# A change to a kernel

A Trainium2 kernel in raw Bass. Each change is traced through the code before it is run; then its result is given, and at the end why.

## The inputs

From the reference program:

~~~python
D_MODEL = 1024
BATCH = 1
SEQ = 512
DEPTH = 1
N_META = 16
CHUNK = 64
PAD_FRONT = (-N_META) % CHUNK
CONV_W = 4
RMS_EPS = 1e-6
L2_EPS = 1e-6
LB_FLOOR = 1e-30
A_HEADS = 4
A_DK = 128
A_DV = 128
B_HEADS = 4
B_DK = 128
B_DV = 128
C_HEADS = 4
C_DK = 64
C_DV = 128
C_GK_RANK = 16
C_GK_NORM = 16.0
BRANCH_W = 512
N_BRANCH = 3
N_GROUPS = 4
EXP_PER_GROUP = 8
EXPERT_HIDDEN = 256
TOP_K = 2
IN_SPLITS = (
    A_HEADS * A_DK,
    A_HEADS * A_DK,
    A_HEADS * A_DV,
    A_HEADS * A_DV,
    B_HEADS * (2 * B_DK + B_DV),
    B_HEADS,
    B_HEADS,
    B_HEADS * B_DV,
    C_HEADS * C_DK,
    C_HEADS * C_DK,
    C_HEADS * C_DV,
    C_GK_RANK,
    C_HEADS * C_DV,
    N_BRANCH * D_MODEL,
)
IN_COLS = sum(IN_SPLITS)
kernel_name = "hybrid_hgrn2_gdn_gla_hmoe"
~~~

The reference program's inputs, by name, type and shape:

~~~text
x: float32 [1, 512, 1024]
meta_tokens: float32 [16, 1024]
norm_mix: float32 [1, 1024]
w_in: float32 [1, 1024, 8728]
hgrn_lb_logits: float32 [1, 512]
hgrn_norm: float32 [1, 128]
gdn_conv: float32 [1, 4, 1536]
gdn_a_log: float32 [1, 4]
gdn_dt_bias: float32 [1, 4]
gdn_norm: float32 [1, 128]
gla_gk_w2: float32 [1, 16, 256]
gla_gk_b: float32 [1, 256]
gla_norm: float32 [1, 128]
w_branch: float32 [1, 3, 512, 1024]
w_out: float32 [1, 1024, 1024]
norm_ffn: float32 [1, 1024]
router_group_w: float32 [1, 1024, 4]
router_group_b: float32 [1, 4]
router_expert_w: float32 [1, 1024, 32]
router_expert_b: float32 [1, 32]
expert_w_gate: float32 [1, 4, 8, 1024, 256]
expert_w_up: float32 [1, 4, 8, 1024, 256]
expert_w_down: float32 [1, 4, 8, 256, 1024]
norm_final: float32 [1024]
~~~

## The kernel

This version passes the check below. Parts that the changes do not touch are left out, as marked.

~~~python
import numpy as np
import concourse.bass as bass
from concourse import mybir
from contextlib import ExitStack
F32 = mybir.dt.float32
I32 = mybir.dt.int32
ALU = mybir.AluOpType
ACT = mybir.ActivationFunctionType
AX = mybir.AxisListType
P = 128
D = 1024
KD = D // P
# ... lines 13 to 15 left out
LEVELS = 7
PADTOK = P + SEQ
NTP = NT + 1
NB, BW = 3, 512
NG, NE, HID = 4, 8, 256
NX = NG * NE
SLOTS = 64
# ... lines 23 to 30 left out
R_NORM, R_LB, R_AN, R_BN, R_CN, R_CONV, R_GKB, R_FFN = 0, 8, 12, 13, 14, 15, 63, 65
NROWS = R_FFN + KD
QUARTER = P // 4
K_ID, K_SEL = 0, P
K_INC = K_SEL + QUARTER
K_STR, K_UP, K_LOW = K_INC + P, K_INC + 2 * P, K_INC + (2 + LEVELS) * P
# ... lines 37 to 44 left out
def constants():
# ... lines 46 to 51 left out
    for l in range(LEVELS):
        up = ((s ^ t) >> l == 1) & (s < t)
# ... lines 54 to 65 left out
    def __init__(self, sem, names, base=0):
        self.sem, self.names, self.at, self.base = sem, names, 0, base
        self.index = {n: k + 1 for k, n in enumerate(names)}
        assert len(self.index) == len(names)
    def after(self, name, i=0):
# ... lines 71 to 75 left out
    def did(self, name):
        assert self.names[self.at % len(self.names)] == name, (name, self.names[self.at % len(self.names)])
        self.at += 1
        return self.sem, 1
def hybrid_trunk(nc, x, meta_tokens, norm_mix, w_in, hgrn_lb_logits, hgrn_norm, gdn_conv, gdn_a_log,
# ... lines 81 to 84 left out
    with ctx:
# ... lines 86 to 88 left out
        def sem(name):
            if name not in sems:
                sems[name] = ctx.enter_context(nc.semaphore(name))
            return sems[name]
        C = sb("C", [P, KCOLS])
        ident, inc, strict = C[:, K_ID:K_ID + P], C[:, K_INC:K_INC + P], C[:, K_STR:K_STR + P]
        reset = C[:, K_RESET:K_RESET + TOK]
        def up(l):
            return C[:, K_UP + l * P:K_UP + (l + 1) * P]
# ... lines 98 to 108 left out
        gates = sb("gates", [P, NB * KD, SEQ])
        yT = sb("yT", [P, NB * BW // P, SEQ])
        ARENA = 29684
# ... lines 112 to 114 left out
        KH, TH = KD // 2, SEQ // 2
# ... lines 116 to 118 left out
        ring = arena[:, o:o + RING * KD * P].rearrange("p (s k c) -> p s k c", s=RING, k=KD)
# ... lines 120 to 122 left out
        WORK = o
# ... lines 124 to 131 left out
        def bank(n, w=512):
            return ps[:, n * 512:n * 512 + w]
# ... lines 134 to 180 left out
        def setup_late_loads(sp):
            sp.dma_start(C[:, K_INC:], consts[:, K_INC:]).then_inc(sem("consts_loaded"), 16)
            sp.dma_start(bcol[:, 0:4], gdn_a_log[0:1, :].broadcast_to([P, 4])).then_inc(sem("small_loaded"), 16)
            sp.dma_start(bcol[:, 4:8], gdn_dt_bias[0:1, :].broadcast_to([P, 4])).then_inc(sem("small_loaded"), 16)
# ... lines 185 to 191 left out
        def setup_vector(v):
            def square(name, src, r, out_):
                v.tensor_tensor_reduce(scr[0:r], src, src, 1.0, 0.0, ALU.mult, ALU.add, accum_out=out_).then_inc(*dve0.did(name))
            def diagonal(i):
                v.wait_ge(*act0.after(f"rs{i}"))
                v.tensor_scalar(diag[:, i * P:(i + 1) * P], ident, ssq[:, i:i + 1], None, ALU.mult).then_inc(*dve0.did(f"d{i}"))
# ... lines 198 to 213 left out
            v.tensor_scalar(dmeta, ident[0:META, 0:META], ssq[0:META, 4:5], None, ALU.mult).then_inc(*dve0.did("dm"))
# ... lines 215 to 255 left out
        def setup_scalar(a):
# ... lines 257 to 260 left out
            def root(i, r, square):
                a.wait_ge(*square)
                a.activation(r, r, ACT.Ln, bias=eps_c[0:r.shape[0]], scale=1.0 / D).then_inc(*act0.did(f"ln{i}"))
# ... lines 264 to 282 left out
        def setup_tensor(t):
# ... lines 284 to 291 left out
            for i in range(NT):
# ... lines 293 to 299 left out
                if i == 0:
                    t.wait_ge(sem("rows_loaded"), 16 * 8)
                    t.transpose(bank(6, NROWS), rowsb, ident[0:NROWS, 0:NROWS]).then_inc(*pe0.did("rows"))
# ... lines 303 to 309 left out
        A_R, B_R, C_R, CH = 4, 4, 2, 2
# ... lines 311 to 346 left out
        def upper_parts(stage, r):
            at = running_bank(stage, r) * 512 + TH
# ... lines 349 to 351 left out
        def gate_rows(stage, r):
            row = {"a": 0, "b": KD, "c": 2 * KD}[stage] + 2 * r
# ... lines 354 to 376 left out
        class Order:
            def __init__(self, name, names):
                self.sem, self.names, self.at = sem(name), names, 0
# ... lines 380 to 383 left out
            def did(self, name):
                assert self.names[self.at] == name, (name, self.names[self.at])
                self.at += 1
                return self.sem, 1
# ... lines 388 to 514 left out
        HP = P // 2
# ... lines 516 to 527 left out
        def mixers_sync(sp):
            for n, (stage, seg, r) in enumerate(blocks):
# ... lines 530 to 533 left out
                if stage == "m":
                    src = bv[:, 0:KD, r * P:(r + 1) * P] if seg == "ab" else bv[:, KD + r % 2 * 2:KD + r % 2 * 2 + 2, r // 2 * 512:(r // 2 + 1) * 512]
                else:
                    at = block_columns(stage, seg, r)
                    src = wv[:, :, at:at + P]
# ... lines 539 to 541 left out
                sp.dma_start(dst, src).then_inc(sem(f"block_loaded{n % RING}"), 16)
        def mixers_gpsimd(g):
# ... lines 544 to 574 left out
            for r in range(B_R):
                g.wait_ge(*(b_pe.after(f"o.{r - 1}") if r else a_pe.after(f"o.{A_R - 1}")))
                g.dma_start(t5(b_gr), rv[0, r].unsqueeze(0).broadcast_to([P, NTP, P])).then_inc(sem("decay_rows"), 16)
                g.dma_start(t5(b_br), rv[1, r].unsqueeze(0).broadcast_to([P, NTP, P])).then_inc(sem("beta_rows"), 16)
            for r in range(C_R):
                mix_weights("g", r)
        def mixers_tensor(t):
# ... lines 582 to 590 left out
            def wait_for_bank(stage, seg, r):
# ... lines 592 to 628 left out
                else:
                    t.wait_ge(*c_dve.after(f"y_{CH - 1}.{C_R - 1}"))
# ... lines 631 to 756 left out
            def block_products(n, lhs, rhs, l):
                for c in range(first_tile(l), NTP):
                    lo, hi = (slice(c * P + h * HP, c * P + (h + 1) * HP) for h in range(2))
                    at = slice(c * HP, (c + 1) * HP)
# ... lines 761 to 825 left out
            for r in range(A_R):
# ... lines 827 to 838 left out
                if r == 2:
# ... lines 840 to 842 left out
                    t.transpose(bank(7)[0:20, P:2 * P], q_beta, ident).then_inc(*pe0.did("gbrow"))
# ... lines 844 to 882 left out
            for r in range(B_R):
# ... lines 884 to 899 left out
                t.wait_ge(*b_dve.after(f"U.{r}"))
# ... lines 901 to 912 left out
                for l in LB:
                    t.wait_ge(*b_dve.after(f"Db.{r}" if l == 1 else f"D{l - 1}.{r}"))
# ... lines 915 to 1044 left out
        def mixers_scalar(a):
# ... lines 1046 to 1103 left out
            def softplus(q, names, r, out_, src):
                na, ne, nl = (f"{n}.{r}" for n in names)
                a.activation(out_, src, ACT.Abs).then_inc(*q.did(na))
# ... lines 1107 to 1198 left out
            for r in range(B_R):
# ... lines 1200 to 1239 left out
                def half_way(l):
                    a.wait_ge(*b_pe.after(f"Z{l}.{r}"))
                    dst, src = (by_half(b_z, l), half_banks(4, l)) if l < LEVELS - 1 else (by_half(b_z, l)[0:HP, 1], half_banks(4, l)[0:HP, 0])
                    a.activation(dst, src, ACT.Copy).then_inc(*b_act.did(f"Z{l}.{r}"))
# ... lines 1244 to 1312 left out
        def mixers_vector(v):
            def tt(q, name, out_, a_, b2, op=ALU.mult):
                v.tensor_tensor(out_, a_, b2, op).then_inc(*q.did(name))
            def pick(q, name, pm, l, src):
                v.tensor_copy(next_spare(), one_c)
                v.copy_predicated(tiles(pm), over(up(l).bitcast(I32), NT), tiles(src)).then_inc(*q.did(name))
# ... lines 1319 to 1358 left out
            def c_finish(r):
                for s in range(CH):
                    v.wait_ge(*c_act.after(f"ri_{s}.{r}"))
                    v.scalar_tensor_tensor(c_zz[s], bank(6 + s), rowsT[:, R_CN:R_CN + 1], c_ee[s], ALU.mult, ALU.mult
                                           ).then_inc(*c_dve.did(f"y1_{s}.{r}"))
                    v.wait_ge(*c_dve.after(f"y1_{s}.{r}"))
                    tt(c_dve, f"y_{s}.{r}", yT[:, 8 + 2 * r + s, :], c_zz[s], c_g[s])
# ... lines 1366 to 1393 left out
            def second_sum(stage, r):
                p, row = pair_no(stage, r), pair_rows(stage, r)[0]
                v.wait_ge(*pair_pe.after(f"P6.{p}"))
                v.wait_ge(*pair_copy.after(f"P1.{p}"))
                v.tensor_tensor(row[:, TH:], running(stage, r), row[:, 0:TH], ALU.add).then_inc(*pair_sum.did(f"U2.{p}"))
            def upper_sums(stage, r):
                p = pair_no(stage, r)
                row, below = pair_rows(stage, r)
# ... lines 1402 to 1407 left out
                v.tensor_tensor(below[:, TH:], running(stage, r), row[:, TH:], ALU.add).then_inc(*pair_sum.did(f"U3.{p}"))
                v.wait_ge(*pair_sum.after(f"U3.{p}"))
                v.tensor_tensor(row, upper_parts(stage, r), row, ALU.add).then_inc(*pair_sum.did(f"upper.{p}"))
            def lower_sums(stage, r):
                p = pair_no(stage, r)
                above, row = pair_rows(stage, r)
# ... lines 1414 to 1416 left out
                v.tensor_tensor(tiles(row, 2), tiles(lower_parts(stage, r), 2), over(row[:, TH:], 2), ALU.add).then_inc(*pair_sum.did(f"lower.{p}"))
# ... lines 1418 to 1430 left out
            def merged_last(n):
                row, sum_ = gates[:, 2 * KD + n, :], gates[:, n, :]
# ... lines 1433 to 1449 left out
                v.scalar_tensor_tensor(q_dec, q_dec, 0.0, q_la, ALU.max, ALU.add).then_inc(*dve0.did("sp"))
# ... lines 1451 to 1550 left out
            def convolve(s, c, src, r, steps=range(4)):
                n = "qkv".index(s)
                v.wait_ge(*block_done("b", s, r))
                for j in steps:
                    at = R_CONV + (3 - j) * 12 + n * 4 + r
                    wc = rowsT[:, at:at + 1]
                    if j == 0:
                        v.tensor_scalar(c, src, wc, None, ALU.mult).then_inc(*b_dve.did(f"{s}0.{r}"))
                    else:
                        v.wait_ge(*b_dve.after(f"{s}{j - 1}.{r}"))
                        v.scalar_tensor_tensor(c[:, j:], src[:, 0:TOK - j], wc, c[:, j:], ALU.mult, ALU.add).then_inc(*b_dve.did(f"{s}{j}.{r}"))
            def less(s, out_, src, sp, r):
                v.wait_ge(*b_act.after(f"l{s}.{r}"))
                v.scalar_tensor_tensor(out_, src, 0.0, sp, ALU.min, ALU.subtract).then_inc(*b_dve.did(f"t{s}.{r}"))
# ... lines 1565 to 1568 left out
            def padding():
                at = WORK + 8 * PADTOK
# ... lines 1571 to 1575 left out
            for r in range(B_R):
# ... lines 1577 to 1622 left out
                v.wait_ge(*b_dve.after(f"U.{r}"))
# ... lines 1624 to 1647 left out
                for l in LB:
                    v.wait_ge(*b_pe.after(f"EZ{l}.{r}"))
                    if l < LEVELS - 1:
                        v.tensor_copy(next_spare(), one_c)
                        v.copy_predicated(by_half(b_e, l), half_mask(up(l), l), half_banks(6, l)).then_inc(*b_dve.did(f"E{l}.{r}"))
                        v.wait_ge(*b_pe.after(f"ZD{l}.{r}"))
                        v.tensor_copy(next_spare(), one_c)
                        v.copy_predicated(by_half(b_d, l), half_mask(low(l), l), half_banks(4, l)).then_inc(*b_dve.did(f"D{l}.{r}"))
# ... lines 1656 to 1674 left out
                for c in range(NTP):
# ... lines 1676 to 1678 left out
                    if c < NT:
                        v.wait_ge(*b_pe.after(f"S{c}.{r}"))
                        src = bank(7)[:, c % 2 * P:(c % 2 + 1) * P]
                        if c == 0:
                            v.tensor_copy(b_s[:, cs], src).then_inc(*b_dve.did(f"S0.{r}"))
# ... lines 1684 to 1693 left out
            for r in range(C_R):
# ... lines 1695 to 1717 left out
                for l in LV:
# ... lines 1719 to 1721 left out
                    if l == 0:
                        for s in range(CH):
                            v.wait_ge(*c_pe.after(f"gd_{s}.{r}"))
                            tt(c_dve, f"Pd_{s}.{r}", tiles(c_pm[s]), tiles(gram_bank(s)), over(ident, NT))
# ... lines 1726 to 1748 left out
                for s in range(CH):
                    v.wait_ge(*c_pe.after(f"gr{LEVELS - 1}_{s}.{r}"))
# ... lines 1751 to 1758 stand in the diff
            v.tensor_tensor(mixed_wo[:, 0], wo_hi[:, 0:KH], wo_lo[:, 0:KH], ALU.subtract).then_inc(*out_mix.did("T1"))
            v.wait_ge(*out_mix.after("T1"))
# ... lines 1761 to 1765 left out
            for p in range(2):
                row = [[gates[:, i * KH:(i + 1) * KH, (2 * p + j) * P:(2 * p + j + 1) * P] for i in range(2)] for j in range(2)]
                s1, s2, s3, s4 = (mixed_rows[p][:, n] for n in range(4))
                v.tensor_tensor(s1, row[1][0], row[1][1], ALU.add).then_inc(*out_mix.did(f"S1.{p}"))
                v.wait_ge(*out_mix.after(f"S1.{p}"))
                v.tensor_tensor(s2, s1, row[0][0], ALU.subtract).then_inc(*out_mix.did(f"S2.{p}"))
                v.wait_ge(*out_mix.after(f"S2.{p}"))
                v.tensor_tensor(s4, row[0][1], s2, ALU.subtract).then_inc(*out_mix.did(f"S4.{p}"))
                v.tensor_tensor(s3, row[0][0], row[1][0], ALU.subtract).then_inc(*out_mix.did(f"S3.{p}"))
# ... lines 1775 to 1778 left out
        def tail():
            mixers_done = [c_dve.after(f"y_{CH - 1}.{C_R - 1}"), c_pe.after(f"ss_{CH - 1}.{C_R - 1}")]
# ... lines 1781 to 1787 left out
            nfin = gates[:, 22:24, :].rearrange("p a t -> p (a t)")
            pe2 = Steps(sem("router_pe"), ["P1.0", "P1.1", "P2.0", "P2.1", "P5.0", "P6.0", "P3.0", "P7.0", "T0", "P4.0", "P5.1", "T1",
# ... lines 1790 to 1792 left out
            place = ["rk", "pos", "sl0", "sl1", "vi", "xe", "xo", "yi"]
# ... lines 1794 to 1798 left out
            dve2 = Steps(sem("router_dve"), rows_order + choose + place + share + [n for part in more for n in part])
# ... lines 1800 to 1802 left out
            at = [0]
            def small(*shape):
                n = int(np.prod(shape))
                at[0] += n
                assert at[0] <= 900
                ap = rw[:, at[0] - n:at[0]]
# ... lines 1809 to 1814 left out
            first_part = [gates[:, 8, :], arena[:, 2 * 3 * 2 * D:2 * 3 * 2 * D + 512]]
            both_parts = gates[:, 17, :]
            last_rows = mixed_rows[1][:, 0]
            def sync(sp):
                for q in mixers_done:
                    sp.wait_ge(*q)
                for n, half in enumerate((wo_lo, wo_hi)):
                    sp.dma_start(half, w_out[0][:, n * 512:(n + 1) * 512].rearrange("(k p) d -> p k d", p=P)).then_inc(sem("out_w"), 16)
                sp.wait_ge(sem("block_done"), where["m", "ab", KD - 1] + 1)
                sp.dma_start(h, x[0].rearrange("(i p) d -> p i d", p=P)).then_inc(sem("x_again"), 16)
                load_weights(sp, 0, 0)
# ... lines 1826 to 1832 stand in the diff
                sp.dma_start(rb[:, NG:], router_expert_b[0:1, :].broadcast_to([P, NX])).then_inc(sem("tail_small"), 16)
            def scalar(a):
# ... lines 1835 to 1838 left out
                for i in range(NT):
# ... lines 1840 to 1845 left out
                    a.activation(r, r, ACT.Ln, bias=eps_c, scale=1.0 / D).then_inc(*act2.did(f"ln{i}"))
# ... lines 1847 to 1963 left out
            xi = lists[:, 0:32].bitcast(I32)
            yi = lists[:, 32:80].bitcast(I32)
            xcol = lists[:, 80:82].bitcast(I32)
# ... lines 1967 to 1988 left out
            def vector(v):
                v.wait_ge(sem("x_again"), 16)
                def turned(i, half=None):
                    lo, n = (0, KD) if half is None else (half * KD // 2, KD // 2)
                    part = "" if half is None else "ab"[half]
                    v.wait_ge(*pe2.after(f"T{i}{part}"))
                    dst = last_rows if half else u2T[:, lo:lo + n, i * P:(i + 1) * P]
                    at = (2, 5)[i // 3] * 512 + lo * P
                    v.tensor_copy(dst, ps[:, at:at + n * P].rearrange("p (k t) -> p k t", k=n)).then_inc(*dve2.did(f"t{i}{part}"))
                def add(name, n, part, *waits):
# ... lines 1999 to 2001 left out
                    v.tensor_tensor(hs, part, hs, ALU.add).then_inc(*dve2.did(name))
# ... lines 2003 to 2005 left out
                def parts(p):
# ... lines 2007 to 2009 left out
                    v.tensor_tensor(u, bank(5), u, ALU.add).then_inc(*dve2.did(f"U{p}"))
                    v.wait_ge(*dve2.after(f"U{p}"))
# ... lines 2012 to 2016 left out
                    add(f"h{n + 3}", n + 3, bank(7), pe2.after(f"P7.{p}"), dve2.after(f"h{n + 2}a"))
                    add(f"h{n + 2}b", n + 2, bank(7))
# ... lines 2019 to 2025 stand in the diff
                turned(0)
                normed(0)
# ... lines 2028 to 2038 left out
                tt("sc", lg[:, 0:first, :], bank(0, first * 36).rearrange("p (i c) -> p i c", i=first),
                   ss2[:, 0:first].unsqueeze(2).broadcast_to([P, first, 36]), ALU.mult)
# ... lines 2041 to 2043 left out
                def wide(ap, n):
                    return ap.unsqueeze(2).broadcast_to([P, NT, n])
# ... lines 2046 to 2052 left out
                tt("og", og.rearrange("p (k i) g -> p k i g", k=2), t4.unsqueeze(1).broadcast_to([P, 2, NT, NG]),
                   mx.unsqueeze(1).unsqueeze(3).broadcast_to([P, 2, NT, NG]), ALU.is_equal)
                tt("el", sel, g32, og[:, 0:NT, :].unsqueeze(3).broadcast_to([P, NT, NG, NE]), ALU.mult)
# ... lines 2056 to 2064 left out
                tt("O", chosen.rearrange("p k (i g e) -> p (k i) g e", i=NT, g=NG), og.unsqueeze(3).broadcast_to([P, 2 * NT, NG, NE]),
                   o12.unsqueeze(2).broadcast_to([P, 2 * NT, NG, NE]), ALU.mult)
                tt("M", mm_, chosen[:, 0, :], chosen[:, 1, :], ALU.add)
                tt("num", numbered, by_expert, NUM.unsqueeze(2).broadcast_to([P, 2 * NT, NX]), ALU.mult)
# ... lines 2069 to 2076 left out
                ts("vi", vi, held, -1.0, ALU.mult, float(NOWHERE), ALU.add)
                ts("xe", xi[0:SLOTS, 0:NX // 2], vi[0:SLOTS, 0:NX:2], WHERE, ALU.bitwise_and)
                ts("xo", xi[SLOTS:P, 0:NX // 2], vi[SLOTS:P, 1:NX:2], WHERE, ALU.bitwise_and)
# ... lines 2080 to 2086 stand in the diff
            sgm = [gates[:, 8, 2 * P + n * P:2 * P + (n + 1) * P] for n in range(2)]
            hT = [gates[:, 9, n * P:(n + 1) * P] for n in range(2)]
            yr = [gates[:, n, :] for n in (10, 11, 17)]
            wgv = expert_w_gate[0].rearrange("g e (p k) h -> (g e) p (k h)", p=P)
# ... lines 2091 to 2097 stand in the diff
            masks, spare_rows = C[:, K_UP:K_UP + WP], gates[:, 18:22, :].rearrange("p a t -> p (a t)")
            weights = [in_one(ARENA - KD * D - WX), in_one(WX), in_one(0), in_one(ARENA - WX),
                       (apart, yT[:, 8:12, :].rearrange("p a t -> p (a t)")),
                       ((masks, spare_rows), gates[:, 12:16, :].rearrange("p a t -> p (a t)"))]
            def gate_and_up(n):
                w_up = weights[n][0]
                return w_up if isinstance(w_up, tuple) else (w_up[:, 0, :], w_up[:, 1, :])
            class Each:
# ... lines 2106 to 2109 left out
                def of(self, e):
                    return self.sem, e + 2
            pair_turned, pair_read = (Each(f"pair_{n}") for n in ("turned", "read"))
# ... lines 2113 to 2129 stand in the diff
                                            in_offset=bass.IndirectOffsetOnAxis(ap=which, axis=0),
                                            bounds_check=SEQ - 1, oob_is_err=False)
            def send_rows(g, rows, which):
                return g.indirect_dma_start(out=y_dram, out_offset=bass.IndirectOffsetOnAxis(ap=which, axis=0),
                                            in_=rows, in_offset=None,
# ... lines 2135 to 2142 stand in the diff
                sp.wait_ge(*pe2.after("P1.1"))
                sp.wait_ge(*out_mix.after("T1"))
# ... lines 2145 to 2154 stand in the diff
                sp.wait_ge(*pe2.after("P3.1"))
                load_down(sp, 3, 3)
                sp.wait_ge(*pe2.after("P7.1"))
                load_second(sp, 3, 3)
# ... lines 2159 to 2161 left out
                sp.wait_ge(*pe2.after("lg"))
                load_down(sp, 4, 4)
# ... lines 2164 to 2202 stand in the diff
                    if j and between:
                        between()
                    for half in range(2):
                        at = j * D + half * 512
                        mm = t.matmul(bank(6 + b)[half * SLOTS:(half + 1) * SLOTS, :], hT[b][:, j * SLOTS:(j + 1) * SLOTS],
                                      weights[n][1][:, at:at + 512], start=(j == 0), stop=(j == 1))
                return mm
            def half_of(n):
                return xT[n // 2 % 2][:, :, n % 2 * SLOTS:(n % 2 + 1) * SLOTS]
            def etensor(t):
# ... lines 2213 to 2231 stand in the diff
                    if e >= 2:
                        t.wait_ge(*hT_read.of(e - 2))
                    t.transpose(bank(4 + e % 2, P), hid[e % 2], ident).then_inc(h_turned.sem, 1)
                def down(e, between=None):
                    t.wait_ge(*hT_read.of(e))
                    t.wait_ge(sem(f"expert_wd{e % U}"), e // U * 16 + 16)
                    if e >= 2:
                        t.wait_ge(*y_read.of(e - 2))
# ... lines 2240 to 2247 stand in the diff
                    if e % 2:
                        turn((e + 3) // 2)
                    turn_hidden(e + 1)
                    down(e)
                    if e == 7:
                        t.wait_ge(*dve2.after("et"))
                        for n in range(2 * NT):
                            for half in range(2):
                                mm = t.matmul(bank(5)[half * SLOTS:(half + 1) * SLOTS, 256:256 + EXTRA], at_slot[:, n, :], at_tile[:, n, :],
# ... lines 2257 to 2259 left out
                up(NX - 3)
# ... lines 2261 to 2264 left out
                up(NX - 2)
                down(NX - 3)
                turn_hidden(NX - 2)
                up(NX - 1)
                down(NX - 2, lambda: turn_hidden(NX - 1))
                down(NX - 1)
            def escalar(a):
                for q in (sig_made, y_read):
                    q.begin(a)
                def sigmoid(e):
                    a.wait_ge(*up_made.of(e))
                    if e >= 2:
                        a.wait_ge(*hidden_made.of(e - 2))
                    a.activation(sgm[e % 2], bank(2 + e % 2, P), ACT.Sigmoid).then_inc(sig_made.sem, 1)
                def result(e):
                    a.wait_ge(*made.of(e))
                    if e >= YR:
                        a.wait_ge(sem(f"expert_stored{e % YR}"), e // YR * 16)
                    a.activation(yr[e % YR], bank(6 + e % 2), ACT.Copy).then_inc(y_read.sem, 1)
# ... lines 2284 to 2293 left out
            def evector(v):
# ... lines 2295 to 2341 left out
                def extra_lists():
# ... lines 2343 to 2345 left out
                    ts("xx", xi[:, NX // 2:], vi[:, 0:EXTRA], WHERE, ALU.bitwise_and)
                    ts("yx", yi[:, NX:], held_x, -2.0, ALU.mult, C[:, K_HALF:K_HALF + 1], ALU.add)
                def read_first_pair():
                    v.wait_ge(sem("first_rows_turned"), 1)
                    v.tensor_copy(xT[0][:, 0:4, :], bank(0).rearrange("p (k t) -> p k t", k=4)).then_inc(sem("first_rows_read"), 1)
                    v.wait_ge(*pair_turned.of(0))
                    v.tensor_copy(xT[0][:, 4:, :], bank(1).rearrange("p (k t) -> p k t", k=4)).then_inc(pair_read.sem, 1)
                def read_pair(q):
                    v.wait_ge(*pair_turned.of(q))
                    if q >= 2:
                        v.wait_ge(*up_made.of(q * 2 - 3))
                    v.tensor_copy(xT[q % 2], ps[:, 0:2 * 512].rearrange("p (k t) -> p k t", k=KD)).then_inc(pair_read.sem, 1)
                def hidden(e):
                    b = e % 2
                    v.wait_ge(*sig_made.of(e))
                    v.tensor_tensor(sgm[b], sgm[b], bank(2 + b, P), ALU.mult).then_inc(gated.sem, 1)
                    v.wait_ge(*gated.of(e))
                    if e >= 2:
                        v.wait_ge(*h_turned.of(e - 2))
                    v.tensor_tensor(hid[b], sgm[b], bank(2 + b, 2 * P)[:, P:], ALU.mult).then_inc(hidden_made.sem, 1)
                def read_hidden(e):
                    v.wait_ge(*h_turned.of(e))
                    if e >= 2:
                        v.wait_ge(*made.of(e - 2))
                    v.tensor_copy(hT[e % 2], bank(4 + e % 2, P)).then_inc(hT_read.sem, 1)
# ... lines 2371 to 2380 stand in the diff
                        read_hidden(e + 1)
                        if e + 2 < NX:
                            hidden(e + 2)
                        if e == NX - 5:
                            read_pair(NX // 2 - 1)
                    else:
                        if e % 2:
                            read_pair((e + 3) // 2)
# ... lines 2389 to 2398 left out
            def egpsimd(g):
                g.wait_ge(*pe2.after("lg"))
# ... lines 2401 to 2417 stand in the diff
                programs[e].append(f)
            ope = Steps(sem("extra_pe"), ["T0", "u0", "h0", "y0"], 1)
            oact = Steps(sem("extra_act"), ["s0", "y0"], 1)
            odve = Steps(sem("extra_dve"), ["T0", "a0", "h0", "c0"], 1)
# ... lines 2422 to 2429 left out
            def osync(sp):
                def body(j):
                    sp.wait_ge(*made.of(NX - 1))
                    for n in range(YR):
                        sp.wait_ge(sem(f"expert_stored{n}"), 16 * len(range(n, NX, YR)))
                    sp.wait_ge(sem("extra_done"), j + 1)
                    e = sp.value_load(tile_of[0:1, bass.ds(j, 1)], min_val=0, max_val=NX - 1)
                    for dst, vw in zip(gate_and_up(0), (wgv, wuv)):
                        sp.dma_start(dst, vw[bass.ds(e, 1)].rearrange("a p m -> p (a m)")).then_inc(sem("extra_w"), 16)
                    sp.dma_start(weights[0][1].rearrange("p (k d) -> p k d", k=2),
# ... lines 2440 to 2442 left out
                for n in range(YR):
                    sp.wait_ge(sem(f"expert_stored{n}"), 16 * len(range(n, NX, YR)))
            def otensor(t):
                ope.begin(t)
                def body(j):
                    t.wait_ge(*oact.rounds(j))
# ... lines 2449 to 2455 stand in the diff
                    t.wait_ge(*odve.after("h0", j))
                    t.transpose(bank(4, P), hid[0], ident).then_inc(*ope.did("h0"))
                    t.wait_ge(*odve.after("c0", j))
                    down_products(t, 0, 0).then_inc(*ope.did("y0"))
                extra(t, body)
            def oscalar(a):
                oact.begin(a)
                a.nop().then_inc(sem("extra_done"), 1)
                def body(j):
                    a.wait_ge(sem("extra_x"), j * 16 + 16)
                    a.wait_ge(*ope.after("u0", j))
                    a.activation(sgm[0], bank(2, P), ACT.Sigmoid).then_inc(*oact.did("s0"))
                    a.wait_ge(*ope.after("y0", j))
                    a.wait_ge(sem("extra_done"), j + 1)
                    a.activation(yr[0], bank(6), ACT.Copy).then_inc(*oact.did("y0"))
                extra(a, body)
            def ovector(v):
                odve.begin(v)
                def body(j):
                    v.wait_ge(sem("extra_x"), j * 16 + 16)
                    v.wait_ge(*ope.after("T0", j))
                    v.tensor_copy(xT[0], ps[:, 0:2 * 512].rearrange("p (k t) -> p k t", k=KD)).then_inc(*odve.did("T0"))
# ... lines 2478 to 2481 left out
                    v.wait_ge(*ope.after("h0", j))
                    v.tensor_copy(hT[0], bank(4, P)).then_inc(*odve.did("c0"))
                extra(v, body)
            def ogpsimd(g):
                for n in range(YR):
                    g.wait_ge(sem(f"expert_stored{n}"), 16 * len(range(n, NX, YR)))
                def body(j):
                    g.wait_ge(sem("extra_done"), j + 1)
                    g.wait_ge(*dve2.after("yi"))
                    g.tensor_copy(xcol[:, 0:1], xi[:, bass.ds(j + NX // 2, 1)]).then_inc(sem("extra_which"), 1)
# ... lines 2492 to 2498 stand in the diff
                    g.wait_ge(sem("extra_stored"), j * 16 + 16)
                    g.nop().then_inc(sem("extra_done"), 1)
# ... lines 2501 to 2503 left out
            yg = [arena[:, n * D:(n + 1) * D] for n in range(2 * NT)]
            FIRST_HALF, SECOND_HALF, WHOLE = (0, D // 2), (D // 2, D), (0, D)
            fpe = Steps(sem("final_pe"), ["sum1", "sum2l", "sum3l"])
# ... lines 2507 to 2513 stand in the diff
            def ftensor(t):
                def parts(i):
                    return (FIRST_HALF, SECOND_HALF) if i == 1 else (FIRST_HALF,)
                def choice(k, i):
                    returned(t, k, i)
                    for lo, hi in parts(i):
                        mm = t.matmul(summed[i][:, lo:hi], choice_diag[:, k, i - 1, :], yg[2 * i + k][:, lo:hi], start=False, stop=(k == 1))
                    return mm
                for i in (1, 2, 3):
                    for lo, hi in parts(i):
                        t.matmul(summed[i][:, lo:hi], ident, h[:, i, lo:hi], start=True, stop=False)
# ... lines 2525 to 2533 left out
            def fvector(v):
                def normed(i, src, part, name):
                    lo, hi = part
                    v.scalar_tensor_tensor(h[:, i, lo:hi], src, ss2[:, i:i + 1], nfin[:, lo:hi], ALU.mult, ALU.mult).then_inc(*fdve.did(name))
                def weighted(k, i, part, name):
                    lo, hi = part
# ... lines 2540 to 2545 stand in the diff
                weighted(0, 0, WHOLE, "a0")
                v.wait_ge(*fdve.after("a0"))
# ... lines 2548 to 2558 left out
                for i in (2, 3):
                    v.wait_ge(*fact.after(f"rs{i}"))
                    normed(i, summed[i], FIRST_HALF, f"o{i}l")
                    normed(i, h[:, i, D // 2:], SECOND_HALF, f"o{i}h")
            def fscalar(a):
                a.preload_act_table_set("natural_log_exp_and_others")
                def square(src, part, total, name):
                    lo, hi = part
                    a.activation(scr2[:, lo:hi], src, ACT.Square, accum_out=total).then_inc(*fact.did(name))
                def root(i, last, bias):
                    r = ss2[:, i:i + 1]
                    a.wait_ge(*fact.after(last))
                    a.activation(r, r, ACT.Ln, bias=bias, scale=1.0 / D).then_inc(*fact.did(f"ln{i}"))
# ... lines 2572 to 2580 left out
                for i, order in ((2, "hl"), (3, "lh")):
                    part_sum, bias = ej[:, 2 * i - 4:2 * i - 3], ej[:, 2 * i - 3:2 * i - 2]
                    for n, part in enumerate(order):
                        a.wait_ge(*(fpe.after(f"sum{i}l") if part == "l" else fdve.after(f"b{i}h")))
                        if i == 2:
                            a.wait_ge(*fact.after("s1"))
                        else:
                            a.wait_ge(*fact.after(f"s2{part}"))
                        src, at = (summed[i], FIRST_HALF) if part == "l" else (h[:, i, D // 2:], SECOND_HALF)
                        square(src, at, ss2[:, i:i + 1] if n else part_sum, f"s{i}{part}")
                        if n == 0:
                            a.wait_ge(*fact.after(f"s{i}{part}"))
                            a.activation(bias, part_sum, ACT.Identity, bias=eps_c, scale=1.0 / D).then_inc(*fact.did(f"part{i}"))
# ... lines 2594 to 2645 left out
~~~

## The check

Each version is built for the chip and then run in the instruction-level simulator with its race detector on. The run must end, and the outputs must be finite and agree with the reference within bounds. A version can fail by a data race, a semaphore race, a deadlock, NaN or inf, wrong values, a read of memory that it has not written, or a refusal by the build. The simulator fills memory that was never written with NaN and refuses most reads of bytes that still belong to an earlier tile. The race detector takes semaphore waits and drains, with what follows from them, as order. Queue order serves between TensorE's matmuls and transposes, except in the row-tile case below; on another engine it does not order a compute instruction's write after an earlier compute instruction's read, whatever the distance. It also counts as data races, when nothing orders them, two engines on one PSUM bank and 32-partition quadrant, reads included; two matmuls from different row tiles of one tiling mode into one bank and quadrant; and two Pool instructions in which different Q7 cores both read or both write the same 16 partitions, the cores being counted from each operand's start partition. A wait on an engine's compute instruction covers its earlier compute instructions. Most reads of SBUF or PSUM bytes last written under another tensor's name are refused, padding included.

## Change 1, to the kernel above

~~~diff
--- before.py
+++ after.py
@@ -1751,8 +1751,8 @@
                     v.wait_ge(*c_dve.after(f"P{LEVELS - 2}_{s}.{r}"))
                     pick(c_dve, f"P{LEVELS - 1}_{s}.{r}", c_pm[s], LEVELS - 1, gram_bank(s))
             merged(KD - 2)
+            c_finish(C_R - 1)
             merged(KD - 1)
-            c_finish(C_R - 1)
             for n in range(KD // 2):
                 merged_last(n)
             v.wait_ge(sem("out_w"), 32)
@@ -1826,7 +1826,6 @@
                 sp.wait_ge(sem("block_done"), len(blocks))
                 sp.wait_ge(*m_dve.after(f"h{KD - 1}"))
                 sp.dma_start(nf, norm_ffn[0:1, :].broadcast_to([P, D])).then_inc(sem("tail_small"), 16)
-                sp.dma_start(nfin, norm_final.unsqueeze(0).broadcast_to([P, D])).then_inc(sem("tail_small"), 16)
                 sp.dma_start(wr[:, :, 0:NG], router_group_w[0].rearrange("(k p) c -> p k c", p=P)).then_inc(sem("tail_small"), 16)
                 sp.dma_start(wr[:, :, NG:], router_expert_w[0].rearrange("(k p) c -> p k c", p=P)).then_inc(sem("tail_small"), 16)
                 sp.dma_start(rb[:, 0:NG], router_group_b[0:1, :].broadcast_to([P, NG])).then_inc(sem("tail_small"), 16)
@@ -2019,7 +2018,7 @@
                 for p in range(2):
                     add(f"h{4 * p}a", 4 * p, bank(2 + p), pe2.after(f"P2.{p}"))
                     add(f"h{4 * p}", 4 * p, first_part[p], act2.after(f"r{p}"), dve2.after(f"h{4 * p}a"))
-                v.wait_ge(sem("tail_small"), 96)
+                v.wait_ge(sem("tail_small"), 80)
                 v.tensor_tensor(wr, wr, rowsT[:, R_FFN:R_FFN + KD].unsqueeze(2).broadcast_to([P, KD, NG + NX]), ALU.mult
                                 ).then_inc(*dve2.did("wn"))
                 parts(0)
@@ -2080,7 +2079,7 @@
                 ts("yi", yi[:, 0:NX], held, -2.0, ALU.mult, C[:, K_HALF:K_HALF + 1], ALU.add)
             for e, f in (("sync", sync), ("scalar", scalar), ("vector", vector), ("tensor", tensor)):
                 programs[e].append(f)
-            xr = [gates[:, 2 * n:2 * n + 2, :].rearrange("p a t -> p (a t)") for n in range(2)]
+            xr = gates[:, 0:2, :].rearrange("p a t -> p (a t)")
             xT = [gates[:, 4 + 2 * n:6 + 2 * n, :].rearrange("p a t -> p (a t)").rearrange("p (k t) -> p k t", k=KD)
                   for n in range(2)]
             hid = [gates[:, 8, n * P:(n + 1) * P] for n in range(2)]
@@ -2091,7 +2090,7 @@
             wuv = expert_w_up[0].rearrange("g e (p k) h -> (g e) p (k h)", p=P)
             wdv = expert_w_down[0].rearrange("g e (k p) d -> (g e) p k d", p=P)
             WX, WP, PAIR = 3 * 2 * D, 2 * D, 2 * SLOTS
-            U, YR, LATE, BY_HALF = 6, len(yr), 2, 2
+            U, GP, YR, LATE, BY_HALF = 6, 7, len(yr), 2, 2
             def in_one(at):
                 return (arena[:, at:at + 2 * WP].rearrange("p (w x) -> p w x", w=2), arena[:, at + 2 * WP:at + WX])
             apart = (arena[:, 2 * WX + 828:2 * WX + 828 + WP], arena[:, ARENA - KD * D:ARENA - KD * D + WP])
@@ -2113,17 +2112,27 @@
             up_made, h_turned, made = (Each(f"expert_{n}") for n in ("up", "h_turned", "out"))
             sig_made, gated, hidden_made, hT_read, y_read = (
                 Each(f"expert_{n}") for n in ("sigmoid", "gated", "hidden", "hT_read", "y_read"))
-            def load_gate(sp, n, e):
-                sp.dma_start(gate_and_up(n)[0], wgv[e]).then_inc(sem(f"expert_wu{n}"), 16)
+            last_place = [gates[:, n:n + 2, :].rearrange("p a t -> p (a t)") for n in (22, 2)]
+            def gate_rows_of(e, k):
+                place, at = e % GP, k
+                view = gate_and_up(place)[0] if place < U else last_place[k // 4]
+                if place == U:
+                    at = k % 4
+                return view[:, at * HID:(at + 1) * HID]
+            def load_gate(sp, e):
+                place = e % GP
+                if place < U:
+                    sp.dma_start(gate_and_up(place)[0], wgv[e]).then_inc(sem(f"expert_wg{place}"), 16)
+                else:
+                    for n, part in enumerate(last_place):
+                        sp.dma_start(part, wgv[e][:, n * D:(n + 1) * D]).then_inc(sem(f"expert_wg{place}"), 16)
             def load_second(sp, n, e):
                 sp.dma_start(gate_and_up(n)[1], wuv[e]).then_inc(sem(f"expert_wu{n}"), 16)
-            def load_up(sp, n, e):
-                load_gate(sp, n, e)
-                load_second(sp, n, e)
             def load_down(sp, n, e):
                 sp.dma_start(weights[n][1].rearrange("p (k d) -> p k d", k=2), wdv[e]).then_inc(sem(f"expert_wd{n}"), 16)
             def load_weights(sp, n, e):
-                load_up(sp, n, e)
+                load_gate(sp, e)
+                load_second(sp, n, e)
                 load_down(sp, n, e)
             def fetch_rows(g, rows, which):
                 return g.indirect_dma_start(out=rows, out_offset=None, in_=u2_dram,
@@ -2135,8 +2144,8 @@
                                             bounds_check=4 * SEQ - 1, oob_is_err=False)
             def esync(sp):
                 load_weights(sp, 1, 1)
-                load_gate(sp, 4, 4)
-                load_gate(sp, 5, 5)
+                load_gate(sp, 4)
+                load_gate(sp, 5)
                 def keep_rows(i):
                     sp.wait_ge(*dve2.after(f"u{i}"))
                     sp.dma_start(u2_dram[i * P:(i + 1) * P, :], u2[:, i, :]).then_inc(sem("rows_kept"), 16)
@@ -2145,10 +2154,10 @@
                 load_second(sp, 4, 4)
                 sp.wait_ge(*pe2.after("P2.1"))
                 sp.wait_ge(*out_mix.after("T4"))
-                load_gate(sp, 3, 3)
+                load_gate(sp, 3)
                 keep_rows(0)
                 sp.wait_ge(*pe2.after("P5.1"))
-                load_gate(sp, 2, 2)
+                load_gate(sp, 2)
                 keep_rows(1)
                 sp.wait_ge(*pe2.after("P6.1"))
                 load_second(sp, 2, 2)
@@ -2164,39 +2173,39 @@
                 sp.wait_ge(sem("rows_kept"), 16 * NT)
                 load_second(sp, 5, 5)
                 load_down(sp, 5, 5)
+                load_gate(sp, U)
                 for e in range(NX - U):
                     if e < BY_HALF:
                         sp.wait_ge(sem("gate_weights_used"), e + 1)
-                        load_gate(sp, e % U, e + U)
+                        load_gate(sp, e + GP)
                         sp.wait_ge(*up_made.of(e))
                         load_second(sp, e % U, e + U)
                         continue
                     sp.wait_ge(*up_made.of(e))
-                    load_up(sp, e % U, e + U)
+                    load_second(sp, e % U, e + U)
+                    if e + GP < NX:
+                        load_gate(sp, e + GP)
+                sp.dma_start(nfin, norm_final.unsqueeze(0).broadcast_to([P, D])).then_inc(sem("last_norm"), 16)
                 for e in range(NX - U - LATE, NX - U):
                     sp.wait_ge(*made.of(e))
                     load_down(sp, e % U, e + U)
-            def turn_rows(t, n, half_turned=None):
+            def turn_rows(t, half_turned=None):
                 for k in range(KD):
-                    mm = t.transpose(bank(k // 4)[:, k % 4 * P:(k % 4 + 1) * P], xr[n][:, k::KD], ident)
+                    mm = t.transpose(bank(k // 4)[:, k % 4 * P:(k % 4 + 1) * P], xr[:, k::KD], ident)
                     if half_turned and k == KD // 2 - 1:
                         mm.then_inc(half_turned, 1)
                 return mm
-            def up_products(t, n, b, toks, gate_used=None, rest_of_rows=None):
-                w_up = weights[n][0] if gate_used is None else gate_and_up(n)
-                for w in range(2 if isinstance(w_up, tuple) else 1):
+            def up_products(t, n, b, toks, e=None, gate_used=None, rest_of_rows=None):
+                for w in range(2):
                     if w and gate_used:
                         mm.then_inc(gate_used, 1)
                     for k in range(KD):
                         if rest_of_rows and w == 0 and k == KD // 2:
                             t.wait_ge(*rest_of_rows)
+                        row = gate_rows_of(e, k) if w == 0 and e is not None else gate_and_up(n)[w][:, k * HID:(k + 1) * HID]
                         for half in range(2):
-                            dst = bank(2 + b)[half * SLOTS:(half + 1) * SLOTS, 0:2 * P]
-                            if isinstance(w_up, tuple):
-                                dst, src = dst[:, w * P:(w + 1) * P], w_up[w].rearrange("p (k h) -> p k h", k=KD)[:, k, half * P:(half + 1) * P]
-                            else:
-                                src = w_up.rearrange("p w (k h) -> p w k h", k=KD)[:, :, k, half * P:(half + 1) * P]
-                            mm = t.matmul(dst, toks[:, k, :], src, start=(k == 0), stop=(k == KD - 1))
+                            dst = bank(2 + b)[half * SLOTS:(half + 1) * SLOTS, w * P:(w + 1) * P]
+                            mm = t.matmul(dst, toks[:, k, :], row[:, half * P:(half + 1) * P], start=(k == 0), stop=(k == KD - 1))
                 return mm
             def down_products(t, n, b, between=None):
                 for j in range(2):
@@ -2213,19 +2222,20 @@
                 for q in (pair_turned, up_made, h_turned, made):
                     q.begin(t)
                 def turn(q):
-                    t.wait_ge(sem(f"pair_x{q % 2}"), q // 2 * 16 + 16)
+                    t.wait_ge(sem("pair_x"), q * 16 + 16)
                     if q:
                         t.wait_ge(*pair_read.of(q - 1))
-                    turn_rows(t, q % 2, None if q else sem("first_rows_turned")).then_inc(pair_turned.sem, 1)
+                    turn_rows(t, None if q else sem("first_rows_turned")).then_inc(pair_turned.sem, 1)
                 def up(e):
-                    t.wait_ge(sem(f"expert_wu{e % U}"), e // U * 32 + 32)
+                    t.wait_ge(sem(f"expert_wg{e % GP}"), (e // GP + 1) * (16 if e % GP < U else 32))
+                    t.wait_ge(sem(f"expert_wu{e % U}"), e // U * 16 + 16)
                     if e == 0:
                         t.wait_ge(sem("first_rows_read"), 1)
                     else:
                         t.wait_ge(*pair_read.of(e // 2))
                     if e >= 2:
                         t.wait_ge(*hidden_made.of(e - 2))
-                    up_products(t, e % U, e % 2, half_of(e), sem("gate_weights_used") if e < BY_HALF else None,
+                    up_products(t, e % U, e % 2, half_of(e), e, sem("gate_weights_used") if e < BY_HALF else None,
                                 None if e else pair_read.of(0)).then_inc(up_made.sem, 1)
                 def turn_hidden(e):
                     t.wait_ge(*hidden_made.of(e))
@@ -2240,8 +2250,8 @@
                     down_products(t, e % U, e % 2, between).then_inc(made.sem, 1)
                 turn(0)
                 up(0)
+                up(1)
                 turn(1)
-                up(1)
                 turn_hidden(0)
                 for e in range(NX - 5):
                     up(e + 2)
@@ -2371,10 +2381,10 @@
                 weights_of_choices()
                 read_first_pair()
                 extra_tiles()
-                read_pair(1)
                 first_extra_tile()
                 hidden(0)
                 hidden(1)
+                read_pair(1)
                 read_hidden(0)
                 for e in range(NX - 1):
                     if e >= NX - 5:
@@ -2401,17 +2411,16 @@
                 g.wait_ge(sem("rows_kept"), 16 * NT)
                 g.wait_ge(*dve2.after("xo"))
                 def fetch_pair(q):
-                    if q >= 2:
-                        g.wait_ge(*pair_turned.of(q - 2))
-                    fetch_rows(g, xr[q % 2], xi[:, q:q + 1]).then_inc(sem(f"pair_x{q % 2}"), 16)
+                    if q:
+                        g.wait_ge(*pair_turned.of(q - 1))
+                    fetch_rows(g, xr, xi[:, q:q + 1]).then_inc(sem("pair_x"), 16)
                 fetch_pair(0)
                 fetch_pair(1)
                 g.wait_ge(*dve2.after("yi"))
                 fetch_pair(2)
-                fetch_pair(3)
                 for e in range(NX):
-                    if e % 2 and (e + 3) // 2 + 2 < NX // 2:
-                        fetch_pair((e + 3) // 2 + 2)
+                    if e % 2 and (e + 3) // 2 + 1 < NX // 2:
+                        fetch_pair((e + 3) // 2 + 1)
                     g.wait_ge(*y_read.of(e))
                     send_rows(g, yr[e % YR], yi[:, e:e + 1]).then_inc(sem(f"expert_stored{e % YR}"), 16)
             for e, f in (("sync", esync), ("scalar", escalar), ("vector", evector), ("tensor", etensor), ("gpsimd", egpsimd)):
@@ -2449,7 +2458,7 @@
                     t.wait_ge(*odve.rounds(j))
                     t.wait_ge(*y_read.of(NX - 1))
                     t.wait_ge(sem("extra_x"), j * 16 + 16)
-                    turn_rows(t, 0).then_inc(*ope.did("T0"))
+                    turn_rows(t).then_inc(*ope.did("T0"))
                     t.wait_ge(sem("extra_w"), j * 48 + 48)
                     t.wait_ge(*odve.after("T0", j))
                     up_products(t, 0, 0, half_of(0)).then_inc(*ope.did("u0"))
@@ -2492,7 +2501,7 @@
                     g.tensor_copy(xcol[:, 1:2], yi[:, bass.ds(j + NX, 1)]).then_inc(sem("extra_which"), 1)
                     g.wait_ge(sem("extra_which"), j * 2 + 2)
                     g.nop().then_inc(sem("extra_seen"), 1)
-                    fetch_rows(g, xr[0][0:SLOTS, :], xcol[0:SLOTS, 0:1]).then_inc(sem("extra_x"), 16)
+                    fetch_rows(g, xr[0:SLOTS, :], xcol[0:SLOTS, 0:1]).then_inc(sem("extra_x"), 16)
                     g.wait_ge(*oact.after("y0", j))
                     g.nop().then_inc(sem("extra_seen"), 1)
                     send_rows(g, yr[0], xcol[:, 1:2]).then_inc(sem("extra_stored"), 16)
@@ -2507,7 +2516,7 @@
             fdve = Steps(sem("final_dve"), ["dg0", "dg1", "a0", "b0", "o0", "a2h", "b2h", "a3h", "o1", "b3h", "o2l", "o2h", "o3l", "o3h"])
             fact = Steps(sem("final_act"), ["s0", "ln0", "rs0", "s1", "ln1", "rs1", "s2h", "part2", "s2l", "ln2", "rs2",
                                             "s3l", "part3", "s3h", "ln3", "rs3"])
-            choice_diag = xr[0][:, 0:2 * 3 * P].rearrange("p (k i t) -> p k i t", k=2, i=3)
+            choice_diag = xr[:, 0:2 * 3 * P].rearrange("p (k i t) -> p k i t", k=2, i=3)
             summed = {1: ps[:, 0:D], 2: bank(2), 3: bank(3)}
             def returned(eng, k, i):
                 eng.wait_ge(sem(f"results_back{k}{i}"), 16)
@@ -2540,6 +2549,7 @@
                     returned(v, k, i)
                     v.scalar_tensor_tensor(h[:, i, lo:hi], yg[2 * i + k][:, lo:hi], c_w[k][:, i:i + 1], h[:, i, lo:hi], ALU.mult, ALU.add
                                            ).then_inc(*fdve.did(name))
+                v.wait_ge(sem("last_norm"), 16)
                 for k in range(2):
                     v.tensor_tensor(choice_diag[:, k], ident.unsqueeze(1).broadcast_to([P, 3, P]),
                                     c_w[k][:, 1:4].unsqueeze(2).broadcast_to([P, 3, P]), ALU.mult).then_inc(*fdve.did(f"dg{k}"))
~~~

### Trace

1. The hunks, in order.
- Vector: `c_finish(C_R - 1)` moves ahead of `merged(KD - 1)`.
- `sync`: the `nfin` load (gates 22:24) is removed, and vector's `tail_small` wait goes from 96 to 80.
- `xr` becomes one buffer, gates 0:2. Gates 2:4 are freed.
- `GP = 7` is added. `last_place` is gates 22:24 plus gates 2:4, with `gate_rows_of`, `load_gate(sp, e)` and semaphores `expert_wg{place}`. `expert_wu` now counts only the second half.
- `esync`: `load_gate(sp, U)` is added before the loop, gates are reloaded seven ahead, and `nfin` is loaded after the loop on `last_norm`.
- `turn_rows` loses an argument. `up_products` always runs two passes into banks 2 and 3.
- `turn` waits on the single `pair_x`; `up` waits on `expert_wg` and `expert_wu`.
- `up(1)` goes before `turn(1)`, and `read_pair(1)` goes after `hidden(1)`.
- Pool: fetches wait for the previous pair and run one less ahead.
- The extra tile and `choice_diag` use `xr`. Final vector waits `last_norm` at 16.

2. `tail_small`: the remaining increments are `nf`, two `wr` and two `rb`, that is 5 × 16 = 80. The wait of 80 is the full sum.

3. The moved `c_finish`: it waits `c_act.after("ri_...")` and writes yT. Its `c_dve` names keep their order, because the merged calls do not appear as `c_dve` steps in the printed lines. The scalar and tensor programs around it are left out, so whether one of them needs `merged(KD - 1)` before `ri` cannot be read here.

4. Pair rows. `fetch_pair(1)` waits `pair_turned.of(0)`, and `turn(0)` needs only `pair_x` at 16. `turn(1)` waits 32 and `pair_read.of(0)`, which `read_first_pair` supplies. Could the new order stall? Tensor runs `turn(0)`, `up(0)`, `up(1)`, `turn(1)`. Vector runs the first read, `hidden(0)`, `hidden(1)`, `read_pair(1)`. `hidden(1)` needs `up(1)`, which no longer stands behind anything of pair 1, and `up(1)` needs `pair_read.of(0)`. `turn(1)` needs no later vector step, and `read_pair(1)` follows it. The chain advances.

5. Middle and last pairs. Tensor at e = 1 runs `turn(2)`, needing 48; Pool's `fetch_pair(2)` stands before its loop and waits `pair_turned.of(1)`. Pool at e = 1 fetches (4 // 2) + 1 = 3 after `pair_turned.of(2)`. Tensor's `turn(3)` is at e = 3. The last fetch is at e = 25: 14 + 1 = 15, waiting `pair_turned.of(14)`, and tensor's `turn(14)` is in its own e = 25 trip, before `down(25)`. Pool has by then waited only for `y_read.of(24)`. At e = 27 the value is 16, not below 16, so no fetch follows. One semaphore serves successive fetches, but each starts only after the turn that waited for the last one's full count, so increments do not mix.

6. PSUM in `up_products`. With two passes, pass 0 fills columns 0:128 of bank 2 + b and pass 1 fills 128:256. Does `start` in pass 1 destroy pass 0? As the Trainium skill's PSUM page states, the first flag clears bits over the bank and quadrants, not data. Pass 0 has already ended its sums. The two halves lie on partitions 0:64 and 64:128, different quadrants, so their groups do not disturb each other.

7. `last_place` shapes. `wgv[e]` is [128, 2048], and D = 1024 columns go to each part. `gate_rows_of` takes `last_place[k // 4]` with at = k % 4, so k = 7 reads columns 768:1024 of the second part. Correct. The count for place 6 is (e // 7 + 1) × 32, against two DMAs of 16 each: e = 6 gives 32, e = 27 gives 128.

8. Reload order of the gates. For e = 0, `gate_weights_used` at 1 precedes loading expert 7 into place 0; for e = 1, expert 8 goes into place 1. A middle trip e = 13 waits `up_made.of(13)`, then loads expert 20, place 20 % 7 = 6, whose previous user was 13. e = 20 waits for `up(20)` and loads expert 27 into place 6. e = 24 loads expert 31 into place 3. e = 25 has 32, skipped. Each reload follows the matching reader.

9. First use of place 6: `load_gate(sp, U)` follows the waits on `pe2.after("lg")` and `rows_kept`, so the projection's readers of gates 2:4 are past. `merged_last(n)` reads gates rows 16 to 23 for n 0:8, 22 and 23 among them; part of `merged` is left out, but `sync` used to write 22:24 far earlier, after `h{KD - 1}`.

10. Now `nfin`, gates 22:24, the same bytes as `last_place[0]`. Which expert uses that place last? The users are 6, 13, 20 and 27. The DMA is issued after `for e in range(NX - U)`, that is after e = 25. Its last wait is `sp.wait_ge(*up_made.of(e))` with e = 25. `of` returns e + 2 = 27, which `begin` plus 26 increments (experts 0 to 25) reaches; it does not cover `up(27)`. The `made.of(24)` and `made.of(25)` waits stand after the DMA, and they would not cover it either.

11. Does anything else order `up(27)` before this DMA? Tensor runs `up(e + 2)` with e = 25, so `up(27)` comes after `up(25)` and `up(26)`. Its waits are `expert_wg6` at 128, `expert_wu3` at 27 // 6 × 16 + 16 = 80, `pair_read.of(13)` and `hidden_made.of(25)`. All look backwards. The 27-expert loads were issued by SP at e = 20 and e = 21. Nothing holds SP for `up(27)`, and nothing makes tensor wait for `last_norm`. In time, SP passes `up_made.of(25)` and sends the DMA at once, while tensor still has `up(26)` and its neighbours to do. `up(27)` then reads gates 22:24 for k = 0 to 3 while or after `nfin` lands there. The pair is unordered on every schedule, and the values would be wrong too.

12. Remaining places. The extra tile loads `gate_and_up(0)` after `made.of(NX - 1)` and reads it with e = None, which matches. `choice_diag` needs 768 of 1024 columns of `xr`. `last_norm` at 16 precedes `dg0` in vector order, so the reads of `nfin` wait for the data.

13. Weighing: pair order, semaphore counts and place arithmetic hold. The certain fault is the final-norm load into gates 22:24, ordered only after `up(25)` although expert 27's gate weights live there. The detector should report an unordered DMA write against a TensorE read before the output comparison. The unseen scalar lines around `c_finish` are a lesser risk. The forecast is a data race.

Verdict before the run: it fails with a data race (chance of passing: 4 in 100).

### Result

The version failed with a data race.

~~~text
RaceCondition: Single-core race (core 0)
WRITE(gates) without proper synchronization with prior op WRITE(gates) that updates expert_wg6 to 112, but this WRITE only waited on expert_wg6 >= 96. Both are SDMA packets (numbered per (queue, engine) ring, over the whole run, in the order their producers registered them): prior is packets on HWDGE queue of SP (qSPDynamicHW) engines 0,1,2,3,4,5,6,7,8,9,10,11,12,13,14,15 (#171 on engine 0); current is packets on HWDGE queue of SP (qSPDynamicHW) engines 0,1,2,3,4,5,6,7,8,9,10,11,12,13,14,15 (#182 on engine 0): same ring (engine 0), but no packet from #171 up to (not including) #182 carries DMB [cut]
Prior Instruction I-340 :  SP DMACopy out=[dt.float32@gates_set+11264:[[12288, 128], [1, 1024]]] in=[dt.float32@in_expert_w_gate_set+7077888:[[2048, 128], [1, 1024]]] queue=qSPDynamicHW mode=Copy oob_is_err=True cce_op=AluOpType.bypass single_packet=False ant_dge_precooked=True  update:S[expert_wg6]+=16
Current Instruction I-356 :  SP DMACopy out=[dt.float32@gates_set+11264:[[12288, 128], [1, 1024]]] in=[dt.float32@in_norm_final_set:[[0, 128], [1, 1024]]] queue=qSPDynamicHW mode=Copy oob_is_err=True cce_op=AluOpType.bypass single_packet=False ant_dge_precooked=True  update:S[last_norm]+=16
~~~

## Trying a fix

Steps 10 and 11 found it: `I-356` is the `nfin` load, `I-340` the first half of expert 27's gate load, taking `expert_wg6` from 96 to 112. SP knew only 96, through `up(20)`. The repair must supply a wait for `up(27)`, whose own wait is for 128.

~~~diff
--- before.py
+++ after.py
@@ -2186,4 +2186,5 @@
                     if e + GP < NX:
                         load_gate(sp, e + GP)
+                sp.wait_ge(*up_made.of((NX - U - 1) // GP * GP + U))
                 sp.dma_start(nfin, norm_final.unsqueeze(0).broadcast_to([P, D])).then_inc(sem("last_norm"), 16)
                 for e in range(NX - U - LATE, NX - U):
~~~

The index is 25 // 7 * 7 + 6 = 27. That wait orders the load after both gate writes and all reads of place 6. No deadlock follows: `up(27)` needs loads issued at e = 20 and e = 21, and neither late down load, for experts 30 and 31. The remaining risk is a later fault in the final part, or one in left-out lines around `merged(KD - 1)`, which the run has likely already passed. A pass is expected. Chance of passing: 88 in 100.

The patched version passed the check.

The pass confirms the missing order, and the patch cures the fault; it was not run on a chip. `load_down` for expert 30 needs `down(24)` and now also stands behind `up(27)`. The one for expert 31 already followed it through `made.of(25)`. The `nfin` load could instead stand below both.

## Why change 1 failed

A load onto bytes that another DMA filled must be ordered after that DMA's write and after the last reader. The Trainium skill's page on DMA says that sharing a queue does not order two writes, and that the completion semaphore does. Before the change, no gate weights were loaded into gates 22:24, so `nfin` could be loaded early and stay.

A chip would be harmed too: nothing keeps the norm row out of gates 22:24 before `up(27)` reads its weights. The size of the error was not run.

The trace in hindsight. The forecast of a data race was right. Step 10 decided it, by listing the users of place 6 and finding that the last wait reaches only expert 25; step 11 showed that no other wait stands in for `up(27)`.

Step 10 is wrong in saying of the `made.of(24)` and `made.of(25)` waits that "they would not cover it either". `made.of(24)` would not, but `down(25)` follows `up(27)` in tensor's e = 25 trip, so `made.of(25)` would have covered it had it stood before the DMA.

Step 13 is also wrong: "The detector should report an unordered DMA write against a TensorE read". The message names two DMA writes of SP. Step 11 had both loads and the count of 128 in hand but did not pair the writes. Its "the values would be wrong too" was not run.

Step 3 rested on left-out lines around `c_finish`, and step 9 partly on the left-out body of `merged`. The patched version keeps both changes and passed, which settles those doubts for the checker.

To carry over. When a late load is moved onto bytes that a rotating buffer has taken over, work out the last user of that place from the modulus and check that the load waits for that user's read, which also covers the DMA write that filled it.
